# A change to a kernel

A Trainium2 kernel in Tile. Each change is traced through the code before it is run; then its result is given, and at the end why.

## The inputs

From the reference program:

~~~python
D_MODEL = 1024
BATCH = 1
SEQ = 512
DEPTH = 2
D_FF = 2816
N_HEADS = 16
N_KV_GROUPS = 2
HEADS_PER_GROUP = N_HEADS // N_KV_GROUPS
HEAD_DIM = 64
CMP_LEN = 32
CMP_STRIDE = 16
CMP_HIDDEN = 256
SEL_LEN = 64
N_SELECT = 16
WINDOW = 512
Q_BLOCK = 128
POOL_WINDOWS = (2, 4, 8, 16)
POOL_GROUP_DIM = 128
POOL_WIDTH = len(POOL_WINDOWS) * POOL_GROUP_DIM
N_BRANCHES = 2
Q_WIDTH = N_HEADS * HEAD_DIM
KV_WIDTH = N_KV_GROUPS * HEAD_DIM
N_NSA_GATES = 3 * N_HEADS
IN_SPLITS = (Q_WIDTH, KV_WIDTH, KV_WIDTH, KV_WIDTH, KV_WIDTH, KV_WIDTH, KV_WIDTH,
             N_NSA_GATES, POOL_WIDTH, N_BRANCHES * D_MODEL)
IN_WIDTH = sum(IN_SPLITS)
RMS_EPS = 1e-6
ALIBI_MAX_BIAS = 8.0
kernel_name = "hybrid_pool_nsa_macaron_gated"
_drawn_inputs = setup_inputs
def setup_inputs(seed: int = 0) -> dict:
    key = jax.random.key(seed)
    ks = jax.random.split(key, 24)
    def dense(k, shape, fan_in):
        return jax.random.normal(k, shape, jnp.float32) * (fan_in ** -0.5)
    def gain(k, shape):
        return 1.0 + 0.01 * jax.random.normal(k, shape, jnp.float32)
    L = DEPTH
    return {
        "x": jax.random.normal(ks[0], (BATCH, SEQ, D_MODEL), jnp.float32),
        "ffn1_norm": gain(ks[1], (L, D_MODEL)),
        "ffn1_w_gate": dense(ks[2], (L, D_MODEL, D_FF), D_MODEL),
        "ffn1_w_up": dense(ks[3], (L, D_MODEL, D_FF), D_MODEL),
        "ffn1_w_down": dense(ks[4], (L, D_FF, D_MODEL), D_FF),
        "mix_norm": gain(ks[5], (L, D_MODEL)),
        "w_in": dense(ks[6], (L, D_MODEL, IN_WIDTH), D_MODEL),
        "cmp_pos": 0.1 * jax.random.normal(ks[7], (L, CMP_LEN, HEAD_DIM), jnp.float32),
        "cmp_k_w1": dense(ks[8], (L, CMP_LEN * HEAD_DIM, CMP_HIDDEN), CMP_LEN * HEAD_DIM),
        "cmp_k_w2": dense(ks[9], (L, CMP_HIDDEN, HEAD_DIM), CMP_HIDDEN),
        "cmp_v_w1": dense(ks[10], (L, CMP_LEN * HEAD_DIM, CMP_HIDDEN), CMP_LEN * HEAD_DIM),
        "cmp_v_w2": dense(ks[11], (L, CMP_HIDDEN, HEAD_DIM), CMP_HIDDEN),
        "pool_w": dense(ks[12], (L, len(POOL_WINDOWS), POOL_GROUP_DIM, POOL_GROUP_DIM), POOL_GROUP_DIM),
        "pool_scale": 1.0 + 0.1 * jax.random.normal(ks[13], (L, POOL_WIDTH), jnp.float32),
        "w_branch_pool": dense(ks[14], (L, POOL_WIDTH, D_MODEL), POOL_WIDTH),
        "w_branch_nsa": dense(ks[15], (L, Q_WIDTH, D_MODEL), Q_WIDTH),
        "w_out": dense(ks[16], (L, D_MODEL, D_MODEL), D_MODEL),
        "ffn2_norm": gain(ks[17], (L, D_MODEL)),
        "ffn2_w_gate": dense(ks[18], (L, D_MODEL, D_FF), D_MODEL),
        "ffn2_w_up": dense(ks[19], (L, D_MODEL, D_FF), D_MODEL),
        "ffn2_w_down": dense(ks[20], (L, D_FF, D_MODEL), D_FF),
        "final_norm": gain(ks[21], (D_MODEL,)),
    }
def setup_inputs(seed=0):
    import zlib
    import numpy as np
    out = dict(_drawn_inputs(seed))
    spreads = {}
    factors = {'ffn1_norm': 8.0,
     'mix_norm': 7.584,
     'cmp_pos': 2.876,
     'ffn2_norm': 8.0,
     'final_norm': 5.479}
    for name, (base, spread) in spreads.items():
        noise = np.random.default_rng([zlib.crc32(name.encode()), seed]).standard_normal(out[name].shape)
        drawn = base * np.exp(spread * noise) if base else spread * noise
        out[name] = __import__('jax').numpy.asarray(drawn.astype(out[name].dtype))
    for name, factor in factors.items():
        out[name] = (out[name] * factor).astype(out[name].dtype)
    return out
~~~

## The kernel

This version passes the check below.

~~~python
from contextlib import ExitStack
import numpy as np
import concourse.bacc as _bacc
import concourse.bass as bass
import concourse.tile as tile
from concourse import mybir
from concourse.bass_utils import run_bass_kernel_spmd
from concourse.masks import make_identity
F32 = mybir.dt.float32
F32R = mybir.dt.float32r
AF = mybir.ActivationFunctionType
ALU = mybir.AluOpType
AX = mybir.AxisListType
P = 128
T = 512
TB = T // P
D = 1024
ND = D // P
DEPTH = 2
NFF = 2816 // P
H = 16
G = 2
DH = 64
NCMP = 31
EPS = 1e-6
MASKED = 1e30
OFF_KC, OFF_KS, OFF_KW, OFF_GATE = 1024, 1280, 1536, 1792
OFF_POOL, OFF_GP, OFF_GA = 1840, 2352, 3376
SLOPES = [float(np.float32(2.0 ** (-(h + 1) / 2))) for h in range(H)]
BANKS = {"mm": 2, "sc": 2, "pt": 3, "pv": 1}
FF_CHUNKS = ((0, 8), (8, 8), (16, 6))
ROWS = {"ffn1_norm": 0, "mix_norm": 16, "ffn2_norm": 32, "final_norm": 48,
        "pool_scale": 56, "cmp_pos": 64}
N_ROWS = 96
def f32(ap):
    return ap.bitcast(F32)
def bc(ap, axis, n):
    return ap.unsqueeze(axis).broadcast_to(
        list(ap.shape[:axis]) + [n] + list(ap.shape[axis:])
    )
class Trunk:
    def __init__(self, ctx, tc, io):
        self.tc, self.nc, self.io = tc, tc.nc, io
        self.dx, self.first = {}, None
        self.sb = ctx.enter_context(tc.tile_pool(name="sb", bufs=1))
        self.ps = ctx.enter_context(
            tc.tile_pool(name="ps", bufs=2, space=bass.MemoryType.PSUM)
        )
        self.dr = ctx.enter_context(
            tc.tile_pool(name="dr", bufs=1, space=bass.MemoryType.DRAM)
        )
    def unit(self, tag, bufs, dt=F32, name=None, shape=(P, T)):
        return self.sb.tile(list(shape), dt, tag=tag, bufs=bufs, name=name or tag)
    def whole(self, shape, name, bufs=1):
        n = int(np.prod(shape[1:]))
        t = self.unit(name, bufs, F32, name, (P, -(-n // 64) * 64))[:, :n]
        return t if len(shape) == 2 else t.rearrange("p (a b) -> p a b", a=shape[1])
    def s(self, name="s"):
        return self.unit("s", 5, F32, name)
    def pr(self, name="pr"):
        return self.unit("pr", 5, F32R, name)
    def big(self, dt, name):
        return self.unit("A", 3, dt, name, (P, 8, T))
    def sm(self, w, name="sm"):
        return self.unit("sm", 12, F32, name, (P, w))
    def bank(self, tag):
        return self.ps.tile([P, T], F32, tag=tag, bufs=BANKS[tag], name="ps_" + tag)
    def load(self, src, kt, cols):
        if self.first is not None:
            v, self.first = self.first, None
            return v
        raw = self.unit("wr", 3, F32, "wr", (P, 2048))
        v = raw[:, : kt * cols].rearrange("p (k c) -> p k c", k=kt)
        self.nc.sync.dma_start(v, src.rearrange("(k p) c -> p k c", p=P))
        return v
    def wsplit(self, v):
        a, b = v.shape[1], v.shape[2]
        out = []
        for nm in ("wh", "wl"):
            t = self.unit("w", 6, F32R, nm, (P, 1024))
            out.append(t[:, : a * b].rearrange("p (a b) -> p a b", a=a))
        hi, lo = out
        self.split(hi, lo, v)
        return hi, lo
    def split(self, hi, lo, src):
        self.nc.scalar.activation(hi, src, AF.Copy)
        self.nc.vector.tensor_sub(lo, src, f32(hi))
    def mm3(self, out, terms, first=True, last=True):
        n = len(terms)
        for i, (lh, ll, rh, rl) in enumerate(terms):
            self.nc.tensor.matmul(out, lh, rh, start=first and i == 0, stop=False)
            self.nc.tensor.matmul(out, lh, rl, start=False, stop=False)
            self.nc.tensor.matmul(out, ll, rh, start=False,
                                  stop=last and i == n - 1)
    def proj(self, tag, w, act):
        out = self.bank(tag)
        hi, lo = w
        self.mm3(
            out,
            [(hi[:, k], lo[:, k], act[k][0], act[k][1]) for k in range(hi.shape[1])],
        )
        return out
    def constants(self):
        nc, io = self.nc, self.io
        const = self.whole
        self.ident = const((P, P), "ident")
        make_identity(nc, self.ident)
        self.ones = const((P, P), "ones")
        nc.vector.memset(self.ones, 1.0)
        small = const((P, 64), "small")
        self.mhalf, self.qcol, self.block = (small[:, a:b] for a, b in ((0, 4), (4, 12), (12, 14)))
        self.ramp = [small[:, a : a + (2 << g)] for g, a in enumerate((16, 18, 22, 30))]
        nc.vector.memset(self.mhalf, -0.5)
        self.cols = const((P, N_ROWS), "cols")
    def load_columns(self, names):
        nc, io = self.nc, self.io
        rows = self.s("rows")[:, :P]
        r0 = min(ROWS[nm] for nm in names)
        n = 0
        for nm in names:
            src = io[nm]
            if nm == "cmp_pos":
                src = src.rearrange("l (a b) c -> (l a) (b c)", b=2)
            elif nm == "final_norm":
                src = src.rearrange("(k c) -> k c", c=P)
            else:
                src = src.rearrange("l (k c) -> (l k) c", c=P)
            r = ROWS[nm] - r0
            n = max(n, r + src.shape[0])
            nc.scalar.dma_start(rows[r : r + src.shape[0]], src)
        pt = self.bank("pv")
        nc.tensor.transpose(pt[:, :n], rows[:n], self.ident[:n, :n])
        nc.vector.tensor_copy(self.cols[:, r0 : r0 + n], pt[:, :n])
    def constants2(self):
        nc = self.nc
        const = self.whole
        self.dist = const((P, T), "dist")
        nc.gpsimd.iota(self.dist, pattern=[[-1, T]], base=384, channel_multiplier=1,
                       allow_small_or_imprecise_dtypes=True)
        nc.gpsimd.affine_select(out=self.dist, in_=self.dist, pattern=[[-1, T]],
                                compare_op=ALU.is_ge, fill=MASKED, base=384,
                                channel_multiplier=1)
        self.distc = const((P, T), "distc")
        for j in range(4):
            sl = self.distc[32 * j : 32 * j + 32]
            nc.gpsimd.iota(sl, pattern=[[1, T]], base=-31, channel_multiplier=-16,
                           allow_small_or_imprecise_dtypes=True)
            nc.gpsimd.affine_select(out=sl, in_=sl, pattern=[[1, T]],
                                    compare_op=ALU.is_ge, fill=MASKED, base=-31,
                                    channel_multiplier=-16)
        for h in range(H):
            e = h % 2
            nc.gpsimd.memset(self.qcol[e * DH : e * DH + DH, h // 2 : h // 2 + 1],
                             -(DH ** -0.5) / SLOPES[h])
        nc.gpsimd.memset(self.block, 0.0)
        for j in range(4):
            nc.gpsimd.memset(self.block[32 * j : 32 * j + 32, j % 2 : j % 2 + 1], 1.0)
        for g in range(4):
            for t in range(2 << g):
                nc.gpsimd.memset(self.ramp[g][:, t : t + 1],
                                 float(np.float32((2 << g) / (t + 1))))
    def gain(self, x, col):
        g = self.cols[:, col : col + 1]
        hi = self.unit("xg", 16, F32R, "xh")
        lo = self.unit("xg", 16, F32R, "xl")
        self.gained = (
            self.nc.scalar.activation(hi, x, AF.Copy, scale=g),
            self.nc.vector.scalar_tensor_tensor(lo, x, g, f32(hi), ALU.mult, ALU.subtract),
        )
        return hi, lo
    def norm_piece(self, d, x, row, split=True):
        nc = self.nc
        if d == 0:
            self.xnext = []
        if split:
            self.xnext.append(self.gain(x, row + d))
        if d == 0:
            self.acc = self.s("acc")
            nc.scalar.activation(self.acc, x, AF.Square)
        else:
            sq = self.s("sq")
            nc.scalar.activation(sq, x, AF.Square)
            nc.vector.tensor_add(self.acc, self.acc, sq)
        if d == ND - 1:
            self.xg, self.inv = self.xnext, None
    def stats(self):
        nc = self.nc
        st = self.bank("pv")
        for tb in range(TB):
            nc.tensor.matmul(st[:, 2 * tb : 2 * tb + 2], self.acc[:, tb * P : tb * P + P],
                             self.ones[:, :2], start=True, stop=True)
        self.inv_rms(st[:, : 2 * TB : 2])
        R = self.inv_rms_rows() if self.xg else None
        self.inv = (self.inv[0], R)
    @property
    def R(self):
        if self.inv is None:
            self.stats()
        return self.inv[1]
    @property
    def rcol(self):
        if self.inv is None:
            self.stats()
        return self.inv[0]
    def inv_rms(self, sums):
        v = self.sm(TB, "v")
        self.nc.vector.tensor_scalar(v, sums, 1.0 / D, EPS, ALU.mult, ALU.add)
        rcol = self.whole((P, TB), "rcol", 2)
        self.nc.gpsimd.tensor_tensor(rcol, v, self.mhalf, op=ALU.pow)
        self.inv = (rcol, None)
    def inv_rms_rows(self):
        nc = self.nc
        dg = self.s("dg").rearrange("p (b c) -> p b c", b=TB)
        nc.vector.tensor_mul(dg, bc(self.ident, 1, TB), bc(self.rcol, 2, P))
        rp = self.bank("pv")
        nc.tensor.matmul(rp, self.ones, dg.rearrange("p b c -> p (b c)"), start=True, stop=True)
        R = self.unit("R", 1, F32, "R")
        nc.vector.tensor_copy(R, rp)
        return R
    def run_steps(self, steps, nxt=0):
        fetches = [i for i, (f, _) in enumerate(steps) if f]
        for i, (_, run) in enumerate(steps):
            while nxt < len(fetches) and (nxt == 0 or fetches[nxt - 1] <= i):
                steps[fetches[nxt]][0]()
                nxt += 1
            run()
    def units(self, src, n, kt, cols, cut, use, rows=False, pre=None):
        steps = []
        per = (kt if rows else cols) // cut
        for b in range(n):
            box = {}
            for u in range(per):
                def fetch(b=b, u=u, box=box):
                    if u == 0:
                        box["raw"] = self.load(src(b), kt, cols)
                    raw, sl = box["raw"], slice(u * cut, u * cut + cut)
                    box[u] = self.wsplit(raw[:, sl] if rows else raw[:, :, sl])
                    if pre:
                        pre(b * per + u)
                def run(b=b, u=u, box=box):
                    use(b * per + u, box.pop(u))
                steps.append((fetch, run))
        return steps
    def ffn(self, wg, wu, wd, on_x):
        nc = self.nc
        steps = []
        for ci, (f0, nf) in enumerate(FF_CHUNKS):
            last = ci == len(FF_CHUNKS) - 1
            st = {"act": []}
            def cols(w, f0=f0):
                return lambda b: w[:, f0 * P + b * 256 : f0 * P + b * 256 + 256]
            def gate(i, w, st=st):
                g = self.proj("sc", w, self.xg)
                z = st[i] = self.s("z")
                nc.vector.tensor_mul(z, g, self.R)
                nc.scalar.activation(z, z, AF.Silu)
            def up(i, w, st=st):
                up = self.proj("pt", w, self.xg)
                if i % 4 == 0:
                    st["t"] = self.big(F32R, "act")
                z, u = st.pop(i), self.s("u")
                nc.vector.tensor_mul(u, up, self.R)
                nc.vector.tensor_mul(u, u, z)
                hi, lo = st["t"][:, i % 4], st["t"][:, 4 + i % 4]
                self.split(hi, lo, u)
                st["act"].append((hi, lo))
            def down(d, w, st=st, last=last):
                o = self.proj("mm", w, st["act"])
                x = self.x[d]
                nc.vector.scalar_tensor_tensor(x, o, 0.5, x, ALU.mult, ALU.add)
                if last:
                    on_x(d, x)
            g = self.units(cols(wg), nf // 2, 8, 256, P, gate)
            u = self.units(cols(wu), nf // 2, 8, 256, P, up)
            for i in range(0, nf, 2):
                steps += g[i : i + 2] + u[i : i + 2]
            steps += self.units(
                lambda b, f0=f0, nf=nf: wd[f0 * P : (f0 + nf) * P, b * 256 : b * 256 + 256],
                4, nf, 256, P, down)
        return steps
    def key_cmp_in(self, j, w):
        p = self.proj("mm", w, self.xg)
        xt = self.unit("pc", 2, F32, "Xc").rearrange("p (g t) -> p g t", g=G)
        for g in range(G):
            for par in range(2):
                rows = slice(g * DH, g * DH + DH)
                self.nc.vector.tensor_mul(xt[par * DH : par * DH + DH, g],
                                          p[rows, par::2], self.R[rows, par::2])
        self.Xc[j] = xt
    def keys(self, br, w):
        nc = self.nc
        p = self.proj("mm", w, self.xg)
        kk = self.s("kk")
        nc.vector.tensor_mul(kk, p, self.R)
        for g in range(G):
            same = slice(g * DH, g * DH + DH)
            other = slice(DH - g * DH, 2 * DH - g * DH)
            src, hi, lo = kk[same], self.KH[g], self.KL[g]
            nc.scalar.activation(hi[same, br], src, AF.Copy)
            nc.vector.tensor_sub(lo[same, br], src, f32(hi[same, br]))
            nc.scalar.activation(hi[other, br], src, AF.Copy)
            nc.vector.tensor_sub(lo[other, br], src, f32(hi[same, br]))
    def values(self, tb):
        nc = self.nc
        p = self.bank("mm")
        blk = slice(tb * P, tb * P + P)
        self.mm3(p[:, :304], [(xh[:, blk], xl[:, blk], self.wvh[:, k, :304],
                               self.wvl[:, k, :304]) for k, (xh, xl) in enumerate(self.xg)])
        pv = p[:, :256].rearrange("p (a c) -> p a c", a=4)
        r = self.rcol[:, tb : tb + 1]
        nc.scalar.activation(self.V[:, tb, :, 0], pv, AF.Copy, scale=r)
        nc.vector.scalar_tensor_tensor(self.V[:, tb, :, 1], pv, r,
                                       f32(self.V[:, tb, :, 0]), ALU.mult, ALU.subtract)
        nc.scalar.activation(self.gates[:, tb], p[:, 256:304], AF.Sigmoid, scale=r)
    def key_value_steps(self, l):
        nc = self.nc
        w_in = self.io["w_in"][l]
        self.Xc = [None, None]
        box = {}
        def fetch_kv(br):
            off = (OFF_KS, OFF_KW)[br]
            if br == 0:
                self.wvh, self.wvl = self.big(F32R, "wvh"), self.big(F32R, "wvl")
            raw = self.load(w_in[:, off : off + 256], 8, 256)
            box[br] = self.wsplit(raw[:, :, :P])
            c = slice(br * P, br * P + P)
            self.split(self.wvh[:, :, c], self.wvl[:, :, c], raw[:, :, P:])
            if br == 1:
                gr = self.s("gr")[:, : 8 * 48].rearrange("p (k c) -> p k c", k=8)
                nc.sync.dma_start(
                    gr, w_in[:, OFF_GATE : OFF_GATE + 48].rearrange("(k p) c -> p k c", p=P))
                self.split(self.wvh[:, :, 256:304], self.wvl[:, :, 256:304], gr)
        def run_kv(br):
            if br == 0:
                self.KH = [self.unit("K", 4, F32R, "KH", (P, 2, T)) for _ in range(G)]
                self.KL = [self.unit("K", 4, F32R, "KL", (P, 2, T)) for _ in range(G)]
            self.keys(br, box.pop(br))
        def run_v(tb):
            if tb == 0:
                self.V = self.unit("V", 1, F32R, "V", (P, TB, 4, 2, DH))
                self.gates = self.unit("gates", 1, F32, "gates", (P, TB, 48))
            self.values(tb)
        steps = self.units(lambda b: w_in[:, OFF_KC : OFF_KC + 256], 1, 8, 256, P, self.key_cmp_in)
        steps += [(lambda br=br: fetch_kv(br), lambda br=br: run_kv(br)) for br in range(2)]
        steps += [(None, lambda tb=tb: run_v(tb)) for tb in range(TB)]
        return steps
    def compress_steps(self, l, which):
        nc, io = self.nc, self.io
        w1 = io[("cmp_k_w1", "cmp_v_w1")[which]][l]
        w2 = io[("cmp_k_w2", "cmp_v_w2")[which]][l]
        pos = self.cols[:, ROWS["cmp_pos"] + 16 * l : ROWS["cmp_pos"] + 16 * l + 16]
        st = {}
        def blocks(i):
            X = self.Xc[which]
            bl = self.s("bl")[:, :256].rearrange("p (k m) -> p k m", k=4)
            nc.vector.memset(bl[:, :, 62:], 0.0)
            b4 = bl[:, :, :62].rearrange("p k (g n) -> p k g n", g=G)
            for g in range(G):
                src = bass.AP(tensor=X.tensor, offset=X[:, g, 4 * i : 4 * i + 1].offset,
                              ap=[list(X.ap[0]), [1, 4], [8, NCMP]])
                nc.vector.tensor_add(b4[:, :, g], src, bc(pos[:, 4 * i : 4 * i + 4], 2, NCMP))
            hl = self.pr("blk").rearrange("p (k r m) -> p k r m", k=4, r=2)
            self.split(hl[:, :, 0], hl[:, :, 1], bl)
            if i == 1:
                st["w2r"] = self.whole((P, 2, DH), "w2r")
                nc.sync.dma_start(st["w2r"], w2.rearrange("(c p) d -> p c d", p=P))
            st[i] = hl.rearrange("p k r m -> p k (r m)")
        def use(i, w):
            if i == 0:
                st["hid"] = self.bank("sc")
            bl = st.pop(i)
            for k in range(4):
                for part in range(2):
                    nc.tensor.matmul(st["hid"][:, :256], bl[:, k], w[part][:, k],
                                     start=i + k + part == 0, stop=i == 3 and k == 3 and part == 1)
        steps = self.units(lambda b: w1[b * 1024 : b * 1024 + 1024], 2, 8, 256, 4, use, rows=True,
                           pre=blocks)
        steps.append((None, lambda: self.compress_out(st["w2r"], st["hid"], which)))
        return steps
    def compress_out(self, w2r, hid, which):
        nc = self.nc
        hs = self.s("hs")[:62, :256]
        nc.scalar.activation(hs, hid[64:126, :256], AF.Copy)
        nc.vector.tensor_add(hs, hid[:62, :256], hs)
        nc.scalar.activation(hs, hs, AF.Gelu_apprx_tanh)
        tp = self.bank("pt")
        for c in range(2):
            nc.tensor.transpose(tp[:, c * 62 : c * 62 + 62], hs[:, c * P : c * P + P],
                                self.ident[:62, :62])
        w2h, w2l = self.pr("w2h"), self.pr("w2l")
        if which == 0:
            hh, hl = self.pr("hh")[:, :124], self.pr("hl")[:, :124]
            self.split(hh, hl, tp[:, :124])
            w2h, w2l = (w[:, :256].rearrange("p (c r d) -> p c r d", c=2, r=2)
                        for w in (w2h, w2l))
            self.split(w2h, w2l, bc(w2r, 2, 2))
            kp = self.bank("pv")
            self.mm3(kp[:, :62], [
                (w2h[:, c].rearrange("p r d -> p (r d)"), w2l[:, c].rearrange("p r d -> p (r d)"),
                 hh[:, c * 62 : c * 62 + 62], hl[:, c * 62 : c * 62 + 62]) for c in range(2)])
            self.Kc = []
            for g in range(G):
                kc = self.unit("Kc", 2, F32R, "Kc", (P, 2, 224))
                nc.gpsimd.memset(f32(kc), 0.0)
                self.split(kc[:, 0, 96:127], kc[:, 1, 96:127], kp[:, g * NCMP : g * NCMP + NCMP])
                self.Kc.append(kc)
            return
        hh, hl = (self.pr(n).rearrange("p (a j n) -> p a j n", a=4, j=4) for n in ("hh", "hl"))
        nc.gpsimd.memset(f32(hh), 0.0)
        nc.gpsimd.memset(f32(hl), 0.0)
        src = bc(tp[:, :124].rearrange("p (a n) -> p a n", a=4), 2, 4)
        for a in range(4):
            self.split(hh[:, a, :, :NCMP], hl[:, a, :, :NCMP], src[:, a])
        w2h, w2l = (w[:, :128].rearrange("p (c d) -> p c d", c=2) for w in (w2h, w2l))
        self.split(w2h, w2l, w2r)
        self.Vc = []
        for g in range(G):
            vp = self.bank("pv")
            self.mm3(vp[:, :DH], [
                (hh[:, 2 * c + g].rearrange("p j n -> p (j n)"),
                 hl[:, 2 * c + g].rearrange("p j n -> p (j n)"), w2h[:, c], w2l[:, c])
                for c in range(2)])
            vm = self.s("vm")[:, :128].rearrange("p (j d) -> p j d", j=2)
            nc.vector.tensor_mul(vm, bc(vp[:, :DH], 1, 2), bc(self.block, 2, DH))
            vc = self.unit("Vc", 2, F32R, "Vc", (P, 2, 2, DH))
            self.split(vc[:, :, 0], vc[:, :, 1], vm)
            self.Vc.append(vc)
    def pool_weights(self, l):
        nc = self.nc
        pw = self.s("pw").rearrange("p (g c) -> p g c", g=4)
        nc.sync.dma_start(pw, self.io["pool_w"][l].rearrange("g c d -> c g d"))
        self.pwh, self.pwl = (self.wvh[:, i : i + 4, 384:] for i in (0, 4))
        self.split(self.pwh, self.pwl, pw)
        self.mixed = self.big(F32R, "mixed")
    def pool_unit(self, l, g, w):
        nc = self.nc
        if g == 0:
            self.pool_weights(l)
        p = self.proj("mm", w, self.xg)
        u = self.s("u")
        nc.vector.tensor_mul(u, p, self.R)
        a = u
        for st in range(g + 1):
            sh = 1 << st
            b = self.s("win")
            nc.vector.tensor_copy(b[:, :sh], a[:, :sh])
            nc.vector.tensor_add(b[:, sh:], a[:, sh:], a[:, : T - sh])
            a = b
        n = 2 << g
        nc.vector.tensor_mul(a[:, :n], a[:, :n], self.ramp[g])
        nc.vector.scalar_tensor_tensor(a, a, 1.0 / n, u, ALU.mult, ALU.subtract)
        dh, dl = self.pr("dh"), self.pr("dl")
        self.split(dh, dl, a)
        self.delta[g] = (dh, dl)
    def pool_mix(self, l, g):
        nc = self.nc
        dh, dl = self.delta.pop(g)
        p = self.bank("mm")
        self.mm3(p, [(self.pwh[:, g], self.pwl[:, g], dh, dl)])
        sc = self.cols[:, ROWS["pool_scale"] + 4 * l + g : ROWS["pool_scale"] + 4 * l + g + 1]
        hi, lo = self.mixed[:, g], self.mixed[:, 4 + g]
        nc.scalar.activation(hi, p, AF.Copy, scale=sc)
        nc.vector.scalar_tensor_tensor(lo, p, sc, f32(hi), ALU.mult, ALU.subtract)
    def query_unit(self, m, w):
        nc = self.nc
        p = self.proj("mm", w, self.xg)
        qn = self.s("qn")
        nc.vector.scalar_tensor_tensor(qn, p, self.qcol[:, m : m + 1], self.R, ALU.mult, ALU.mult)
        for e in range(2):
            q = self.unit("x", 8, F32R, "q")
            me, other = slice(e * DH, e * DH + DH), slice(DH - e * DH, 2 * DH - e * DH)
            nc.scalar.activation(q[me], qn[me], AF.Copy)
            nc.vector.tensor_sub(q[other], qn[me], f32(q[me]))
            self.qs[2 * m + e] = q
    def cmp_probs(self, qd):
        nc = self.nc
        kc = self.Kc[qd // 2]
        sp = self.bank("sc")
        for j in range(4):
            for part in range(2):
                nc.tensor.matmul(sp, kc[:, part, 96 - 32 * j : 224 - 32 * j], self.qs[4 * qd + j],
                                 start=j + part == 0, stop=j == 3 and part == 1)
        st = self.s("st")
        nc.vector.tensor_add(st, sp, self.distc)
        tp = self.bank("pt")
        for qb in range(TB):
            nc.tensor.transpose(tp[:, qb * P : qb * P + P], st[:, qb * P : qb * P + P], self.ident)
        t3 = tp.rearrange("p (a n) -> p a n", n=32)
        m = self.sm(16, "mc")
        nc.vector.tensor_reduce(m, t3, axis=AX.X, op=ALU.min)
        nc.vector.tensor_scalar(m, m, 1e20, None, ALU.min)
        e = self.s("ec")
        e3 = e.rearrange("p (a n) -> p a n", n=32)
        nc.vector.tensor_sub(e3, t3, bc(m, 2, 32))
        for j in range(4):
            ej = e3[:, j::4]
            nc.scalar.activation(ej, ej, AF.Exp, scale=-SLOPES[4 * qd + j])
        c = self.sm(16, "cc")
        nc.vector.tensor_reduce(c, e3, axis=AX.X, op=ALU.add)
        nc.vector.tensor_scalar(c, c, 1e-30, None, ALU.max)
        nc.vector.reciprocal(c, c)
        c3 = c.rearrange("p (b j) -> p b j", j=4)
        nc.vector.tensor_mul(c3, c3, self.gates[:, :, 12 * qd : 12 * qd + 12 : 3])
        nc.gpsimd.tensor_mul(e3, e3, bc(c, 2, 32))
        tp = self.bank("pt")
        for qb in range(TB):
            nc.tensor.transpose(tp[:, qb * P : qb * P + P], e[:, qb * P : qb * P + P], self.ident)
        self.pc[qd] = []
        for e in range(2):
            pc = self.unit("pc", 2, F32R, "pc")
            me, other = slice(e * DH, e * DH + DH), slice(DH - e * DH, 2 * DH - e * DH)
            nc.scalar.activation(pc[me], tp[me], AF.Copy)
            nc.vector.tensor_sub(pc[other], tp[me], f32(pc[me]))
            self.pc[qd].append(pc)
    def head_probs(self, h):
        nc = self.nc
        g, q = h // 8, self.qs.pop(h)
        m, c = self.sm(8, "m"), self.sm(8, "c")
        probs = self.probs[h] = {}
        def slot():
            i = self.tpos % 16
            self.tpos += 1
            return self.tbuf[i // 8][:, i % 8]
        def softmax_num(t, sp, i, nk):
            nc.vector.tensor_tensor_reduce(t, sp, self.dist[:, T - nk :], SLOPES[h], 3e38,
                                           ALU.add, ALU.min, m[:, i : i + 1])
            nc.scalar.activation(t, t, AF.Exp, scale=-1.0, bias=m[:, i : i + 1],
                                 accum_out=c[:, i : i + 1])
        for qb in range(TB):
            nk = P * (qb + 1)
            qq = q[:, qb * P : qb * P + P]
            if qb < 2:
                sp = self.bank("sc")[:, : 2 * nk]
                for i, K in enumerate((self.KH[g], self.KL[g])):
                    nc.tensor.matmul(sp, qq, K[:, :, :nk], start=i == 0, stop=i == 1)
                t2 = slot()[:, : 2 * nk].rearrange("p (r k) -> p r k", r=2)
                s2 = sp.rearrange("p (r k) -> p r k", r=2)
                for br in range(2):
                    softmax_num(t2[:, br], s2[:, br], 2 * qb + br, nk)
                    probs[qb, br] = t2[:, br]
            else:
                for br in range(2):
                    sp = self.bank("sc")[:, :nk]
                    for i, K in enumerate((self.KH[g], self.KL[g])):
                        nc.tensor.matmul(sp, qq, K[:, br, :nk], start=i == 0, stop=i == 1)
                    t = slot()[:, :nk]
                    softmax_num(t, sp, 2 * qb + br, nk)
                    probs[qb, br] = t
            ci = c[:, 2 * qb : 2 * qb + 2]
            nc.vector.reciprocal(ci, ci)
            nc.vector.tensor_mul(ci, ci, self.gates[:, qb, 3 * h + 1 : 3 * h + 3])
            for br in range(2):
                t = probs[qb, br]
                nc.vector.tensor_scalar(t, t, ci[:, br : br + 1], None, ALU.mult)
    def head_out(self, h):
        nc = self.nc
        g, probs = h // 8, self.probs.pop(h)
        ops = []
        for br in range(2):
            for kbs in ((0,), (1,), (2, 3)):
                tp = self.bank("pt")
                w, place = 0, []
                for kb in kbs:
                    place.append((kb, w))
                    for qb in range(kb, TB):
                        nc.tensor.transpose(tp[:, w : w + P],
                                            probs[qb, br][:, kb * P : kb * P + P], self.ident)
                        w += P
                ph, pl = self.pr("ph"), self.pr("pl")
                self.split(ph[:, :w], pl[:, :w], tp[:, :w])
                for kb, w0 in place:
                    n = T - kb * P
                    for pp in (ph, pl):
                        ops.append((self.V[:, kb, 2 * br + g].rearrange("p a d -> p (a d)"),
                                    pp[:, w0 : w0 + n], n))
        ops.append((self.Vc[g][:, h % 2].rearrange("p a d -> p (a d)"),
                    self.pc[h // 4][h % 4 // 2], T))
        out = self.bank("pv")
        for i, (lhsT, rhs, n) in enumerate(ops):
            nc.tensor.matmul(out[:, T - n :], lhsT, rhs, start=i == 0, stop=i == len(ops) - 1)
        tmp = self.s("otmp")
        nc.scalar.activation(tmp[:DH], out[DH:], AF.Copy)
        r = (h % 2) * DH
        nc.vector.tensor_add(self.o[r : r + DH, h // 2], out[:DH], tmp[:DH])
    def mixer(self, l, on_x):
        nc, io = self.nc, self.io
        w_in = io["w_in"][l]
        def scratch(name):
            return self.dr.tile([ND, P, T], F32, tag=f"{name}{l}", name=f"{name}{l}")
        dx, dP, dB, dA = (scratch(n) for n in ("dx", "dP", "dB", "dA"))
        self.dx[l] = dx
        self.qs, self.pc, self.probs, self.delta = {}, {}, {}, {}
        def win(off):
            return lambda b: w_in[:, off + b * 256 : off + b * 256 + 256]
        def gate_to(dst):
            def use(d, w):
                p = self.proj("mm", w, self.xg)
                z = self.s("z")
                nc.vector.tensor_mul(z, p, self.R)
                nc.sync.dma_start(dst[d], z)
            return use
        def branch_pool(i, w):
            mixed = [(self.mixed[:, g], self.mixed[:, 4 + g]) for g in range(4)]
            for j in range(2):
                c = slice(j * P, j * P + P)
                p = self.proj("mm", (w[0][:, :, c], w[1][:, :, c]), mixed)
                z = self.s("bp")
                nc.scalar.activation(z, p, AF.Copy)
                nc.sync.dma_start(dB[2 * i + j], z)
        def pairs(off, use):
            return self.units(win(off), 4, 8, 256, P, use)
        q = pairs(0, self.query_unit)
        gp, ga = pairs(OFF_GP, gate_to(dP)), pairs(OFF_GA, gate_to(dA))
        u = self.units(win(OFF_POOL), 2, 8, 256, P, lambda g, w: self.pool_unit(l, g, w))
        bp = self.units(lambda b: io["w_branch_pool"][l][:, b * T : b * T + T], 2, 4, T, 256,
                        branch_pool)
        steps = self.key_value_steps(l)
        ck, cv = self.compress_steps(l, 0), self.compress_steps(l, 1)
        mix = [(None, lambda g=g: self.pool_mix(l, g)) for g in range(4)]
        steps += [ck[0], u[0], ck[1], u[1], ck[2], mix[0], u[2], ck[3], mix[1], u[3], cv[0],
                  mix[2], q[0], cv[1], ck[4], q[1], mix[3], cv[2], bp[0], cv[3], bp[1], cv[4],
                  bp[2]]
        def start():
            self.tbuf, self.tpos = [self.big(F32, "tbuf") for _ in range(2)], 0
            self.o = self.big(F32, "o")
        steps += [bp[3], (None, start)]
        fill = [gp[0:1] + q[2:3], gp[1:2] + q[3:4], gp[2:3], gp[3:4],
                gp[4:5] + q[4:5], gp[5:6] + q[5:6], gp[6:7], gp[7:8],
                ga[0:1] + q[6:7], ga[1:2] + q[7:8], ga[2:3], ga[3:4],
                ga[4:5], ga[5:6], ga[6:7], ga[7:8]]
        for h in range(H):
            if h % 4 == 0:
                steps.append((None, lambda h=h: self.cmp_probs(h // 4)))
            steps.append((None, lambda h=h: self.head_probs(h)))
            if h:
                steps.append((None, lambda h=h: self.head_out(h - 1)))
            steps += fill[h]
        steps.append((None, lambda: self.head_out(H - 1)))
        oh, merged, streams, nx = [], [], {}, [None] * ND
        box = {}
        def split_out():
            for k in range(ND):
                hi, lo = self.unit("xg", 16, F32R, "oh"), self.unit("xg", 16, F32R, "ol")
                self.split(hi, lo, self.o[:, k])
                oh.append((hi, lo))
            box["mh"], box["ml"] = self.big(F32R, "mh"), self.big(F32R, "ml")
        steps.append((None, split_out))
        def pre_nsa(d):
            tiles = [self.s("sA")] + [self.unit("pr", 5, F32, n) for n in ("sP", "bP")]
            for t, src in zip(tiles, (dA, dP, dB)):
                nc.sync.dma_start(t, src[d])
            for t in tiles[:2]:
                nc.scalar.activation(t, t, AF.Sigmoid)
            nc.gpsimd.tensor_mul(tiles[2], tiles[2], tiles[1])
            streams[d] = tiles
        def pre_nsa2(d):
            for i in ((0, 1) if d == 0 else (d + 1,)):
                if i < ND:
                    pre_nsa(i)
        def branch_nsa(d, w):
            p = self.proj("mm", w, oh)
            sA, _, mP = streams.pop(d)
            nc.vector.tensor_mul(sA, p, sA)
            nc.vector.tensor_add(sA, sA, mP)
            hi, lo = box["mh"][:, d], box["ml"][:, d]
            self.split(hi, lo, sA)
            merged.append((hi, lo))
        def pre_out(d):
            nx[d] = self.unit("x", 8, F32, "x")
            nc.sync.dma_start(nx[d], dx[d])
        def out(d, w):
            p = self.proj("mm", w, merged)
            nc.vector.tensor_add(nx[d], p, nx[d])
            on_x(d, nx[d])
            if d == ND - 1:
                self.x = nx
        def cols(name):
            return lambda b: io[name][l][:, b * 256 : b * 256 + 256]
        steps += self.units(cols("w_branch_nsa"), 4, 8, 256, P, branch_nsa, pre=pre_nsa2)
        steps += self.units(cols("w_out"), 4, 8, 256, P, out, pre=pre_out)
        return steps
    def run(self):
        nc, io = self.nc, self.io
        xin = self.big(F32, "xin").rearrange("p k t -> p (k t)").rearrange(
            "p (b c) -> p b c", b=TB)
        self.constants()
        self.load_columns(["ffn1_norm"])
        steps = self.steps()
        for i in range(4):
            nc.sync.dma_start(
                xin[:, :, i * 256 : i * 256 + 256],
                io["x"][0, :, i * 256 : i * 256 + 256].rearrange("(b p) c -> p b c", p=P),
            )
        self.first = self.unit("wr", 3, F32, "wr", (P, 2048)).rearrange("p (k c) -> p k c", k=8)
        for c in (slice(0, P), slice(P, 2 * P)):
            nc.sync.dma_start(self.first[:, :, c],
                              io["ffn1_w_gate"][0][:, c].rearrange("(k p) c -> p k c", p=P))
        self.x, self.xg = [self.unit("x", 8, F32, "x") for _ in range(ND)], []
        tps = []
        for d in range(ND):
            tp = self.bank(("mm", "sc", "pt", "mm", "sc", "pt", "pt", "pv")[d])
            for tb in range(TB):
                nc.tensor.transpose(tp[:, tb * P : tb * P + P],
                                    xin[:, tb, d * P : d * P + P], self.ident)
            self.xg.append(self.gain(tp, ROWS["ffn1_norm"] + d))
            tps.append(tp)
            if d == 5:
                with self.tc.issue_after(self.gained[0].ins), \
                        self.tc.issue_after(self.gained[1].ins):
                    steps[0][0]()
                    nc.vector.tensor_copy(self.x[1], tps[1])
        ms = self.sm(TB, "ms")
        sq = self.big(F32, "sq").rearrange("p k t -> p (k t)")[:, :D]
        with self.tc.issue_after(self.gained[0].ins), self.tc.issue_after(self.gained[1].ins):
            for d in (4, 0, 2, 7, 3, 5, 6):
                if d in (4, 7):
                    nc.scalar.activation(self.x[d], tps[d], AF.Copy)
                else:
                    nc.vector.tensor_copy(self.x[d], tps[d])
            steps[1][0]()
            for tb in range(TB):
                nc.scalar.activation(sq, xin[:, tb], AF.Square, accum_out=ms[:, tb : tb + 1])
            steps[2][0]()
        self.inv_rms(ms)
        self.inv = (self.inv[0], self.inv_rms_rows())
        self.load_columns(["mix_norm", "ffn2_norm", "final_norm", "pool_scale", "cmp_pos"])
        self.constants2()
        self.run_steps(steps, 3)
        self.stats()
        for d in range(ND):
            g = ROWS["final_norm"] + d
            nc.vector.tensor_scalar(self.x[d], self.x[d], self.cols[:, g : g + 1], None, ALU.mult)
        ot = [self.big(F32, "ot").rearrange("p k t -> p (k t)") for _ in range(2)]
        for tb in range(TB):
            row = ot[tb // 2][:, (tb % 2) * D : (tb % 2) * D + D]
            r = self.rcol[:, tb : tb + 1]
            for i in range(2):
                tp = self.bank(("mm", "sc", "pt", "mm", "sc", "pt", "pt", "mm")[2 * tb + i])
                for j in range(4):
                    nc.tensor.transpose(tp[:, j * P : j * P + P],
                                        self.x[4 * i + j][:, tb * P : tb * P + P], self.ident)
                dst = row[:, i * T : i * T + T]
                if i == 0:
                    nc.scalar.activation(dst, tp, AF.Copy, scale=r)
                else:
                    nc.vector.tensor_scalar(dst, tp, r, None, ALU.mult)
                nc.sync.dma_start(io["out"][0, tb * P : tb * P + P, i * T : i * T + T], dst)
    def steps(self):
        io = self.io
        steps = []
        for l in range(DEPTH):
            final = l == DEPTH - 1
            def to_mix(d, x, l=l):
                self.norm_piece(d, x, ROWS["mix_norm"] + 8 * l)
                self.nc.sync.dma_start(self.dx[l][d], x)
            def to_ffn2(d, x, l=l):
                self.norm_piece(d, x, ROWS["ffn2_norm"] + 8 * l)
            def to_next(d, x, l=l, final=final):
                self.norm_piece(d, x, ROWS["ffn1_norm"] + 8 * (l + 1), split=not final)
            f1, f2 = ([io[f"{n}_w_{m}"][l] for m in ("gate", "up", "down")]
                      for n in ("ffn1", "ffn2"))
            steps += self.ffn(*f1, to_mix) + self.mixer(l, to_ffn2) + self.ffn(*f2, to_next)
        return steps
def trunk(tc, io):
    with ExitStack() as ctx:
        Trunk(ctx, tc, io).run()
def kernel(**inputs):
    arrays = {n: np.ascontiguousarray(a) for n, a in inputs.items()}
    nc = _bacc.Bacc("TRN2", target_bir_lowering=False, num_devices=1)
    io = {
        n: nc.dram_tensor(f"in_{n}_dram", a.shape, mybir.dt.from_np(a.dtype),
                          kind="ExternalInput").ap()
        for n, a in arrays.items()
    }
    io["out"] = nc.dram_tensor("out_0_dram", arrays["x"].shape,
                               mybir.dt.from_np(arrays["x"].dtype), kind="ExternalOutput").ap()
    with tile.TileContext(nc) as tc:
        trunk(tc, io)
    r = run_bass_kernel_spmd(nc, [{f"in_{n}_dram": a for n, a in arrays.items()}], core_ids=[0])
    return r.results[0]["out_0_dram"]
~~~

## The check

Each version is built for the chip and then run in the instruction-level simulator with its race detector on. The run must end, and the outputs must be finite and agree with the reference within bounds. A version can fail by a data race, a semaphore race, a deadlock, NaN or inf, wrong values, a read of memory that it has not written, or a refusal by the build. The simulator fills memory that was never written with NaN and refuses most reads of bytes that still belong to an earlier tile. Tile gives a tile its slot at its first write; tiles of one tag take their slots in the order in which the code first writes them, while other ready work may be reordered; a deadlock over slots is found when the kernel is built.

## Change 1, to the kernel above

~~~diff
--- before.py
+++ after.py
@@ -83,8 +83,9 @@
         self.split(hi, lo, v)
         return hi, lo
     def split(self, hi, lo, src):
-        self.nc.scalar.activation(hi, src, AF.Copy)
+        first = self.nc.scalar.activation(hi, src, AF.Copy)
         self.nc.vector.tensor_sub(lo, src, f32(hi))
+        return first
     def mm3(self, out, terms, first=True, last=True):
         n = len(terms)
         for i, (lh, ll, rh, rl) in enumerate(terms):
@@ -641,7 +642,7 @@
         def split_out():
             for k in range(ND):
                 hi, lo = self.unit("xg", 16, F32R, "oh"), self.unit("xg", 16, F32R, "ol")
-                self.split(hi, lo, self.o[:, k])
+                box["last"] = self.split(hi, lo, self.o[:, k])
                 oh.append((hi, lo))
             box["mh"], box["ml"] = self.big(F32R, "mh"), self.big(F32R, "ml")
         steps.append((None, split_out))
@@ -649,15 +650,22 @@
             tiles = [self.s("sA")] + [self.unit("pr", 5, F32, n) for n in ("sP", "bP")]
             for t, src in zip(tiles, (dA, dP, dB)):
                 nc.sync.dma_start(t, src[d])
-            for t in tiles[:2]:
-                nc.scalar.activation(t, t, AF.Sigmoid)
-            nc.gpsimd.tensor_mul(tiles[2], tiles[2], tiles[1])
             streams[d] = tiles
         def pre_nsa2(d):
             for i in ((0, 1) if d == 0 else (d + 1,)):
                 if i < ND:
                     pre_nsa(i)
+        def gate_streams(d):
+            for t in streams[d][:2]:
+                nc.scalar.activation(t, t, AF.Sigmoid)
+            nc.gpsimd.tensor_mul(streams[d][2], streams[d][2], streams[d][1])
         def branch_nsa(d, w):
+            if d == 0:
+                with self.tc.issue_after(box["last"].ins):
+                    gate_streams(0)
+                    gate_streams(1)
+            elif d < ND - 1:
+                gate_streams(d + 1)
             p = self.proj("mm", w, oh)
             sA, _, mP = streams.pop(d)
             nc.vector.tensor_mul(sA, p, sA)
~~~

### Trace

**Step 1. The diff, hunk by hunk.**
- `split` keeps the ScalarE instruction that writes `hi` and returns it. No tile changes.
- `split_out` stores that return in `box["last"]` for k = 0..7. It touches the `xg` tiles and `self.o`.
- `pre_nsa` loses two sigmoids and the GpSimd multiply. It still creates `sA` (tag `s`, 5 slots), and `sP` and `bP` (tag `pr`, 5 slots), with three DMAs.
- The new `gate_streams(d)` holds the removed instructions.
- `branch_nsa` calls it for 0 and 1 inside `issue_after(box["last"].ins)` at d = 0, and for d + 1 at d = 1..6.

**Step 2. Names and returns.**
Does `.ins` exist on the returned object? `run` already uses `self.gained[0].ins`, and that object also comes from `nc.scalar.activation`. `box["last"]` is written in the `split_out` step, which stands before the first `branch_nsa` step. `box` is the mixer's own dict, and the `box` inside `units` is a separate local. Other callers of `split` ignore the return value. This closes.

**Step 3. Is every stream gated exactly once?**
d = 0 gates 0 and 1, d = 1 gates 2, and d = 6 gates 7. d = 7 fails `d < ND - 1` and gates nothing. That gives 0..7, once each.
Does `streams[d + 1]` exist at that point? `run_steps` issues fetch k+1 before run k. Before run d = 0, the fetch for d = 1 has called `pre_nsa(2)`. Before run d = 1, `pre_nsa(3)` has run. Before run d = 6, the fetch for 7 calls `pre_nsa2(7)`, where i = 8 is refused, and stream 7 was made at fetch 6. The indices are right and so are the values: sigmoid of A and P, then B times P, all before `streams.pop(d)`.

**Step 4. Operands.**
The sigmoids run in place on SBUF F32 tiles. The GpSimd multiply has all its operands in SBUF. These are the old instructions at new positions, and their engines may access that memory.

**Step 5. When are streams 0 and 1 created?**
The tail of the step list is: `head_probs(15)`, `head_out(14)`, `fill[15] = ga[7:8]`, `head_out(15)`, `split_out`, `branch_nsa(0)`, and so on. The steps `head_out(15)` and `split_out` have fetch None.
At i = the index of `ga[7]`, `fetches[nxt - 1]` is that same index, so `<= i` holds and the fetch of `branch_nsa(0)` is called. It calls `pre_nsa2(0)`, hence `pre_nsa(0)` and `pre_nsa(1)`. The next test sees an index above i and stops.
So before run `ga[7]`, and before all of `head_out(15)`, the code writes these tiles:
- tag `s`: sA0, sA1.
- tag `pr`: sP0, bP0, sP1, bP1.

The DMAs read dA, dP and dB at rows 0 and 1, which much earlier steps wrote.

**Step 6. The `s` tag over that window.**
sA0 and sA1 hold two of 5 slots until `branch_nsa(0)` and `branch_nsa(1)`. Run `ga[7]` needs one `z` and `head_out(15)` needs one `otmp`, so three slots suffice. The old version held sA just as long.

**Step 7. The `pr` tag over that window: can `head_out(15)` obtain its tiles?**
It makes six pairs through `ph, pl = self.pr("ph"), self.pr("pl")`, each pair filled by `self.split(ph[:, :w], pl[:, :w], tp[:, :w])`.
Before the change, the last reader of sP0 was the multiply in `pre_nsa(0)`, which needed only DMAs and sigmoids. sP0 and sP1 therefore came free, bP0 and bP1 stayed, and 5 − 2 = 3 slots served the pairs.
After the change, the last reader of sP0 is the multiply in `gate_streams(0)`, traced in run `branch_nsa(0)`. The holders are sP0, bP0, sP1 and bP1, four of 5. Earlier `ph`/`pl` tiles of `head_out(14)` do come free, because their readers depend on none of this.
One slot remains. The first `ph` of `head_out(15)` takes it. Its `pl` is the next first write of the tag and needs a second slot.

**Step 8. Which release could serve `pl`?**
- `ph`: `tensor_sub(lo, src, f32(hi))` reads `ph` while writing `pl`, and the output matmuls read it later. It cannot be released before `pl` is written.
- bP0 and bP1: each is read as `mP` in `tensor_add(sA, sA, mP)` of `branch_nsa`. That needs `self.proj("mm", w, oh)`, which needs all of `oh`, whose last pieces come from `self.o[:, 7]`.
- sP0 and sP1: each is released by the multiply of `gate_streams`, after the sigmoid on the same tile.

**Step 9. Can the sigmoids be scheduled ahead, since ready work may be reordered?**
Their data is ready once the DMAs land, so on data alone they could move in front of `head_out(15)`. But they are traced inside `with self.tc.issue_after(box["last"].ins)`, which gives each ScalarE instruction of the block an edge from the last split activation. That activation reads `self.o[:, 7]` (k = 7).
`head_out(15)` writes half of it: h // 2 = 7, r = 64, through `nc.vector.tensor_add(self.o[r : r + DH, h // 2], ...)`. That add reads `out`, whose matmuls take every `ph` and `pl` of head 15, the first `pl` included.

The cycle is:
`pl` of `head_out(15)` waits for a `pr` slot → the slot waits for the multiply of `gate_streams(0)` or `(1)` → the multiply waits for the sigmoid of sP → the sigmoid waits for the last split → that split waits for `o[:, 7]` → `o[:, 7]` waits for the matmuls over `pl`.
Every link is a printed dependency or a slot. Starting the six later pairs in another order does not help, since each pair needs two slots at once and one is available.

**Step 10. Could first-write order put sP0 and the rest after head 15's tiles?**
Tiles of one tag are first written in code order, and the four stream DMAs come first. So the four slots are taken before `ph`. The DMAs depend only on DRAM rows already stored, and nothing delays them past `ph`.

**Step 11. Remaining places.**
Later trips, taken alone: at run d = 0 the code has streams 0, 1 and 2, six `pr` tiles against 5 slots. sP2 and bP2 need two slots, with one free plus sP0 or sP1 after gating. The DMAs of `pre_nsa(2)` come before the gating in code, but the gating does not depend on them, so reordering could satisfy this. It is not reached. No race appears, since the moved instructions keep their data dependencies under Tile.

**Step 12. Weighing.**
The slot cycle of steps 7 to 9 holds on every schedule, already in layer 0, and it is met while the build schedules the kernel. The arithmetic of the gating would be correct. The forecast is a deadlock over tag `pr`, found by the build.

Verdict before the run: it deadlocks (chance of passing: 3 in 100).

### Result

The version deadlocked.

~~~text
DeadlockException: Deadlock detected!
Tile w2r_12270 (needed by I-12271, InstDMACopy from kernel.py::367) is waiting for a slot of tag 'w2r' (without tag= or offset=, a tile's tag is its name) of pool 'sb' (bufs=1); all of that tag's slots are held by w2r_11982.
Tile ps_pt_6379 (needed by I-6380, InstMatmult from kernel.py::567) is waiting for a slot of tag 'pt' of pool 'ps' (bufs=3); all of that tag's slots are held by ps_pt_6354, ps_pt_6363, ps_pt_6371.
Tile pl_6360 (needed by I-6362, InstTensorTensor from kernel.py::87) is waiting for a slot of tag 'pr' of pool 'sb' (bufs=5); all of that tag's slots are held by bP_6316, bP_6322, ph_6359, sP_6315, sP_6321.
Tile wh_6548 (needed by I-6550, InstActivation from kernel.py::86) is waiting for a slot of tag 'w' of pool 'sb' (bufs=6); all of that tag's slots are held by wh_6310, wh_6459, wh_6506, wl_6311, wl_6460, wl_6507.
Tile wr_6756 (needed by I-6757, InstDMACopy from kernel.py::74) is waiting for a slot of tag 'wr' (without tag= or offset=, a tile's tag is its name) of pool 'sb' (bufs=3); all of that tag's slots are held by wr_6504, wr_6590, wr_6676.
Tile ps_mm_6561 (needed by I-6562, InstMatmult from kernel.py::92) is waiting for a slot of tag 'mm' of pool 'ps' (bufs=2); all of that tag's slots are held by ps_mm_6475, ps_mm_6519.
If the tiles on a line above must be live at the same time, raise bufs= for their tag or give some of them another tag.
  line 785, in kernel: with tile.TileContext(nc) as tc:
~~~

## Trying a fix

Steps 7 to 9 found it: `pl_6360` lacks a `pr` slot, held by `ph_6359`, `sP_6315`, `bP_6316`, `sP_6321`, `bP_6322`. Head 15 needs two free slots; fetching stream 1 only with `branch_nsa(1)` supplies three and keeps the late gating.

~~~diff
--- before.py
+++ after.py
@@ -652,8 +652,4 @@
                 nc.sync.dma_start(t, src[d])
             streams[d] = tiles
-        def pre_nsa2(d):
-            for i in ((0, 1) if d == 0 else (d + 1,)):
-                if i < ND:
-                    pre_nsa(i)
         def gate_streams(d):
             for t in streams[d][:2]:
@@ -685,5 +681,5 @@
         def cols(name):
             return lambda b: io[name][l][:, b * 256 : b * 256 + 256]
-        steps += self.units(cols("w_branch_nsa"), 4, 8, 256, P, branch_nsa, pre=pre_nsa2)
+        steps += self.units(cols("w_branch_nsa"), 4, 8, 256, P, branch_nsa, pre=pre_nsa)
         steps += self.units(cols("w_out"), 4, 8, 256, P, out, pre=pre_out)
         return steps
~~~

Only `sP` and `bP` of stream 0 precede `head_out(15)`, leaving three `pr` slots for its pairs, as before the change. `run_steps` fetches stream d + 1 before run d, so every `gate_streams` call finds its entry. Stream 1 brings the count to four; stream 2 follows the gating in code and takes the spare slot and a released `sP`. No tile grows. A remaining risk is another slot cycle hidden by the first. Chance of passing: 92 in 100.

The patched version passed the check.

The pass confirms that building and simulation succeed with one stream prefetched before `head_out(15)`; the patched version was not run on a chip. The patch cures the fault for the check and keeps the gating of streams 0 and 1 behind the last split. It gives up prefetch distance: streams 1 to 7 are each fetched one unit later, so stream 1's loads lose their early start ahead of head 15.

## Why change 1 failed

Tiles of one tag are first written in code order, as the text of the check states, and a slot frees only after its tile's last access, read or write; for these `pr` tiles that is the last reader. A prefetch therefore holds its slots ahead of any later pair in the code.

In the passing kernel the sigmoids and the multiply stood in `pre_nsa` with no edge from the last split, so both sP slots came free and three slots served the pairs of head 15.

On a chip. The build stops while the instructions are being ordered, so no program exists and nothing reaches a chip.

The trace in hindsight. The forecast was right, and by the real cause. Steps 5, 7, 8 and 9 decided it, and the message confirms the holders and the waiting tile.

Step 9's "the six later pairs" is right only as all six pairs of head 15, which come later in the code than the stream tiles. Two branches times three `kbs` groups give six pairs in all, so five come after the first. The cycle does not depend on it.

Step 11's doubt about six `pr` tiles does not arise in the patched version: only streams 0 and 1, four tiles, are written in code before run d = 0, and stream 2 is fetched after it. Its pass therefore leaves that doubt open. Whether change 1 would build without `issue_after` was not run either.

To carry over. When the last reader of a prefetched tile is moved behind an ordering edge or another dependency, count the tag's slots between the prefetch and that point, including pairs such as `ph`/`pl` that must be live together. Then check whether the instruction that the reader now waits for, or anything that instruction depends on, needs a slot of that tag: here the last split needs none itself, but the matmuls behind `o[:, 7]` do.
